# A change to a kernel

A Trainium2 kernel in raw Bass for eight cores. Each change is traced through the code before it is run; then its result is given, and at the end why.

## The inputs

From the reference program:

~~~python
D_MODEL = 1024
BATCH = 4
SEQ = 4096
DEPTH = 1
CHUNK = 64
N_META = 16
Q_BLOCK = 128
D_CONV = 512
CONV_WIDTH = 31
N_HEADS = 8
QK_NOPE = 64
QK_ROPE = 32
V_HEAD = 64
D_ATTN = N_HEADS * V_HEAD
Q_LORA = 384
KV_LORA = 256
ROPE_THETA = 10000.0
D_MIX = D_CONV + D_ATTN
D_IN = 2 * D_CONV + Q_LORA + KV_LORA + QK_ROPE
D_FF = 2816
FFN_CONV_WIDTH = 3
EPS = 1e-6
NEG = -1e30
def setup_inputs(seed: int = 0) -> dict:
    key = jax.random.key(seed)
    ks = jax.random.split(key, 24)
    f32 = jnp.float32
    def nrm(k, shape, scale):
        return jax.random.normal(k, shape, f32) * scale
    def gain(k, shape):
        return 1.0 + 0.02 * jax.random.normal(k, shape, f32)
    L = DEPTH
    return {
        'x': jax.random.normal(ks[0], (BATCH, SEQ, D_MODEL), f32),
        'meta_tokens': nrm(ks[1], (N_META, D_MODEL), 1.0),
        'mix_norm_g': gain(ks[2], (L, D_MODEL)),
        'w_in': nrm(ks[3], (L, D_MODEL, D_IN), D_MODEL ** -0.5),
        'q_norm_g': gain(ks[4], (L, Q_LORA)),
        'w_uq': nrm(ks[5], (L, Q_LORA, N_HEADS * (QK_NOPE + QK_ROPE)), Q_LORA ** -0.5),
        'kv_norm_g': gain(ks[6], (L, KV_LORA)),
        'w_ukv': nrm(ks[7], (L, KV_LORA, N_HEADS * (QK_NOPE + V_HEAD)), KV_LORA ** -0.5),
        'conv_w': nrm(ks[8], (L, CONV_WIDTH, D_CONV), CONV_WIDTH ** -0.5),
        'conv_b': nrm(ks[9], (L, D_CONV), 0.02),
        'conv_ln_g': gain(ks[10], (L, D_CONV)),
        'conv_ln_b': nrm(ks[11], (L, D_CONV), 0.02),
        'conv_out_g': gain(ks[12], (L, D_CONV)),
        'attn_out_g': gain(ks[13], (L, D_ATTN)),
        'w_out': nrm(ks[14], (L, D_MIX, D_MODEL), D_MIX ** -0.5),
        'ffn_norm_g': gain(ks[15], (L, D_MODEL)),
        'w_ffn_up': nrm(ks[16], (L, D_MODEL, 2 * D_FF), D_MODEL ** -0.5),
        'ffn_conv_w': nrm(ks[17], (L, FFN_CONV_WIDTH, 2 * D_FF), FFN_CONV_WIDTH ** -0.5),
        'ffn_conv_b': nrm(ks[18], (L, 2 * D_FF), 0.02),
        'w_ffn_down': nrm(ks[19], (L, D_FF, D_MODEL), D_FF ** -0.5),
        'final_norm_g': gain(ks[20], (D_MODEL,)),
    }
~~~

## The kernel

This version passes the check below. Parts that the changes do not touch are left out, as marked.

~~~python
import numpy as np
import ml_dtypes
from contextlib import ExitStack
import concourse.bass as bass
import concourse.mybir as mybir
from concourse.bass_utils import run_bass_kernel_spmd
F32 = mybir.dt.float32
BF = mybir.dt.bfloat16
AF = mybir.ActivationFunctionType
ALU = mybir.AluOpType
D = 1024
SEG = 512
SEGW = SEG + 2
NQ = 4 * SEGW
HALO = 32
NOWN = 2048
NPRE = 2048
NMETA = 16
NK = NPRE + NMETA + NOWN
KOWN = NPRE + NMETA
# ... lines 21 to 23 left out
V_GOUT = 0
# ... lines 25 to 30 left out
NV = V_FB + 44
# ... lines 32 to 43 left out
    def up(self, name, shape, dt=F32):
        sz = self._size(shape, dt)
        off = self.lo
        self.lo += sz
        assert self.lo <= self.hi, ("SBUF overflow", name, self.lo, self.hi)
        self.n += 1
        return self.nc.alloc_sbuf_tensor_at("%s_%d" % (name, self.n), list(shape), dt, offset=off)
# ... lines 51 to 58 left out
def build():
# ... lines 60 to 62 left out
        return nc.dram_tensor(name, list(shape), dt, kind="ExternalOutput" if out else "ExternalInput")
# ... lines 64 to 87 left out
    h1_d = nc.dram_tensor("h1_spill", [NOWN, D], F32, kind="Internal")
    A = Arena(nc)
# ... lines 90 to 92 left out
    vecs = A.up("vecs", [128, NV])
# ... lines 94 to 102 left out
    ps = es.enter_context(nc.psum_tensor("ps", [128, 8, 512], F32))
    psb = ps.bitcast(BF)
    mark_persist = A.lo
    ckvnT = A.up("ckvnT", [128, 2, NK], BF)
    krotT = A.up("krotT", [32, NK], BF)
    cqnT = A.up("cqnT", [128, 3, NOWN], BF)
    cqnH = A.up("cqnH", [128, 3, 8], BF)
    wuq = A.up("wuq", [128, 3, 8, 128], BF)
    wk = A.up("wk", [128, 2, 512], BF)
    wv = A.up("wv", [128, 2, 512], BF)
    mark_lat = A.lo
    diag = A.up("diag", [128, 4, 31, 128], BF)
    uT = A.up("uT", [128, 4, 4, HALO + SEG], BF)
# ... lines 116 to 131 left out
    A.lo = mark1
# ... lines 133 to 138 left out
    A.lo = mark_lat
    top_hi = A.hi
    KTs = [A.down("KT%d" % i, [128, NK], BF) for i in range(4)]
    QTs = [A.down("QT%d" % i, [128, 4, SEGW], BF) for i in range(4)]
    wout = A.down("wout", [128, 8, D], BF)
    otok = A.down("otok", [128, 16, 512], BF)
    ohal = A.down("ohal", [8, 512], BF)
    Vts = [A.up("Vt%d" % i, [128, 33, 2, 65], BF) for i in range(2)]
    PTs = [A.up("PT%d" % i, [128, 1024], BF) for i in range(3)]
# ... lines 148 to 154 stand in the diff
    gfin = A.up("gfin", [128, D])
    nT2 = A.up("nT2", [128, 8, 4, SEGW], BF)
    wups = [A.up("wup%d" % i, [128, 8, 256], BF) for i in range(4)]
    mark_act = A.lo
    actT = A.up("actT", [128, 22, 4, SEG], BF)
    wdn = A.up("wdn", [128, 22, D], BF)
    A.lo = mark_act
    gffn = A.up("gffn", [128, D])
# ... lines 163 to 168 left out
    A.lo = mark_swT
    accs = [[A.up("acc%d_%d" % (i, z), [128, SEG]) for z in range(2)] for i in range(3)]
    sgs = [A.up("sg%d" % i, [128, SEG]) for i in range(2)]
    A.lo = nT2_lo = mark_persist + 4096
# ... lines 173 to 177 left out
    def sem(name):
        return es.enter_context(nc.semaphore(name))
    B1 = []
    for g in range(4):
        for bi, (r0, nb) in enumerate(blocks_of(512)):
            B1.append((xp_d, g * 512 + r0, nb, r0, g, g * 512 + r0, None, g * 4 + bi, None))
    B1.append((meta_d, 0, NMETA, 0, 4, NPRE, None, 16, None))
    B1.append((xh_d, 0, 128, 0, 5, None, -1, None, 0))
    for g in range(4):
        for bi, (r0, nb) in enumerate(blocks_of(512)):
            B1.append((xw_d, g * 512 + r0, nb, r0, 6 + g, KOWN + g * 512 + r0, g * 512 + r0,
                       17 + g * 4 + bi, 1 + g * 4 + bi))
# ... lines 190 to 192 left out
    for b, blk in enumerate(B1):
        if blk[5] is not None:
            kv_at[b] = len(U1)
            U1.append((b, "kv", sum(u[1] == "kv" for u in U1)))
        if blk[6] is not None:
            q_at[b] = len(U1)
            U1.append((b, "q", sum(u[1] == "q" for u in U1)))
    NU1 = len(U1)
    kv_order = [n for n, u in enumerate(U1) if u[1] == "kv"]
    q_order = [n for n, u in enumerate(U1) if u[1] == "q"]
# ... lines 203 to 205 left out
    for b, blk in enumerate(B1):
        group_last[blk[4]] = b
    GL = []
    for g in range(5, 10):
        ntok = 128 if g == 5 else 512
        for i in range(4):
            GL.append((g, i, g - 6, ntok, group_last[g] + 5 + i))
# ... lines 213 to 268 left out
    def uin(i, k, tap):
        return uT[:, i, :, tap:tap + 2] if k < 0 else uT[:, i, k, 2 + tap:2 + tap + SEG]
    def sw_cols(i, k):
        return swH[:, i, :] if k < 0 else swT[:, i, k * SEG:(k + 1) * SEG]
    END2 = [(s_sw, 20), (s_t2, 20), (s_psq, 5), (s_pcv, 20), (s_sws, 5), (s_csw, 1)]
    def tok_cols(tile, halo, kc, k, r):
        return halo[:, kc, :] if k < 0 else tile[:, kc, k * SEG + r:k * SEG + r + 128]
    s_ropeq = sem("ropeq_loaded")
    s_wst = [sem("wout_staged%d" % i) for i in range(2)]
    s_wout = sem("wout_scaled")
    s_msk = sem("mask_rows_loaded")
    s_mem3 = sem("pool_memsets3")
# ... lines 281 to 297 stand in the diff
                banks += [[(j * 512 + r, 128, 96, j * 4 + r // 128, 0)] for r in range(0, 512, 128)]
                banks += [[(KOWN + j * 512 + r, 128, 96, 17 + j * 4 + r // 128, 0)] for r in range(0, 512, 128)]
            banks += [[(k * 512 + r, 128, 97, k * 4 + r // 128, 0)] for r in range(0, 512, 128)]
            dia = [(KOWN + k * 512 + 128 * d, 128, 105, 17 + k * 4 + d, 128 * d) for d in range(4)]
            banks += [[dia[0]], [dia[1], dia[3]], [(NPRE, NMETA, 96, 16, 0)], [dia[2]]]
            ng = len(banks) // 2
            for gi in range(ng):
                grp = []
                for bk in range(2):
                    c0 = 0
                    for (kc0, nk, K, bi, qo) in banks[2 * gi + bk]:
                        grp.append((kc0, nk, K, bi, qo, bk * 512 + c0))
# ... lines 310 to 315 stand in the diff
        ng = sum(x[0] == "G" for x in us)
        g = 0
        for x in us:
            out.append(x)
            if x[0] == "G":
                g += 1
                while done < len(extra) and done * ng < len(extra) * g:
# ... lines 323 to 379 stand in the diff
    UPU = [(j, k) for j in range(22) for k in range(4)]
    s_gains5 = sem("gains5_loaded")
    s_swr = sem("swish_rstd")
    s_osq = sem("o_squared")
    s_oms = sem("o_means")
    s_orstd = sem("o_rstd")
    s_potr = sem("o_transposed")
    s_oT = sem("oT_copied")
# ... lines 388 to 415 left out
    def sp_program(e):
# ... lines 417 to 419 left out
        for b, (src, row, nb, r0, g, kcol, wcol, ck, cq) in enumerate(B1):
# ... lines 421 to 427 left out
            if b == 2:
                e.dma_start(vecs[:], vecs_d.ap()).then_inc(s_vecs, 16)
# ... lines 430 to 432 left out
        for i in range(4):
            e.dma_start(KTs[i][64:96, :], krotT[:, :]).then_inc(s_msk, 16)
            e.dma_start(KTs[i][96:113, :], maskk_d.ap()).then_inc(s_msk, 16)
            e.dma_start(QTs[i][96:113, :, :].rearrange("p k c -> p (k c)"), maskq_d.ap()).then_inc(s_msk, 16)
        for (s, v) in END2:
            e.wait_ge(s, v)
        e.dma_start(ropeq[64:128, :, :].rearrange("p k c -> p (k c)"), ropeq_d.ap()).then_inc(s_ropeq, 16)
        for n in range(16):
            if n >= 2:
                e.wait_ge(s_wout, n - 1)
            kc, hf = n // 2, n % 2
            e.dma_start(wstage[n % 2][:], wout_d.ap()[:, kc, hf * 512:(hf + 1) * 512]).then_inc(s_wst[n % 2], 16)
# ... lines 445 to 474 left out
    def pool_program(e):
# ... lines 476 to 480 left out
        for kc in range(8):
            e.dma_start(win[:, kc, 0:1024], win_d.ap()[:, kc, 0:1024], max_dma_last_dim=8192).then_inc(s_wglu, 16)
        for kc in range(3):
            e.dma_start(wuq[:, kc, :], wuq_d.ap()[:, kc, :], max_dma_last_dim=8192).then_inc(s_w3, 16)
        for kc in range(2):
            e.dma_start(wk[:, kc, :], wk_d.ap()[:, kc, :], max_dma_last_dim=8192).then_inc(s_w3, 16)
            e.dma_start(wv[:, kc, :], wv_d.ap()[:, kc, :], max_dma_last_dim=8192).then_inc(s_w3, 16)
        e.wait_ge(s_mhalf, 1)
        e.wait_ge(s_mem, 2)
        for t in range(STEPS1):
            b = t - 6
            if 0 <= b < NB1:
                nb = B1[b][2]
                for n in units_of(b):
                    e.wait_ge(s_usq, n + 1)
                    e.tensor_scalar(statu[:nb, 3 * n + 1:3 * n + 2], statu[:nb, 3 * n:3 * n + 1], EPS, None, ALU.add).then_inc(s_ume, 1)
# ... lines 497 to 499 left out
            if 0 <= b < NB1:
                nb = B1[b][2]
                e.wait_ge(s_xsq, b + 1)
                e.tensor_scalar(stat1[:nb, 3 * b + 1:3 * b + 2], stat1[:nb, 3 * b:3 * b + 1], EPS, None, ALU.add).then_inc(s_xme, 1)
# ... lines 504 to 507 left out
        for ti, (k, n) in enumerate(C2):
            e.wait_ge(s_sw, 4 * ti + 4)
            if ti >= 1:
                e.wait_ge(s_psw, ti)
            if k < 0:
                e.tensor_tensor(swsq[:, :, 0:8], swH[:], swH[:], ALU.mult).then_inc(s_sws, 1)
            else:
                e.tensor_tensor(swsq[:], swT[:, :, k * SEG:(k + 1) * SEG], swT[:, :, k * SEG:(k + 1) * SEG], ALU.mult).then_inc(s_sws, 1)
        e.wait_ge(s_csw, 1)
        e.tensor_tensor(statc[:, 2, 0:17], statc[:, 0, 0:17], mhalf[:, 0:1].broadcast_to([128, 17]), ALU.pow).then_inc(s_swr, 1)
        for (s, v) in END2:
# ... lines 519 to 528 stand in the diff
            e.dma_start(wups[j][:], wup_d.ap()[j], max_dma_last_dim=8192).then_inc(s_wup[j], 16)
        for t in range(NF1 + 4):
            n = t
            if n < NF1:
                nb = F1B[n][2]
                e.wait_ge(s_oms, n + 1)
                e.tensor_tensor(statc[:nb, 2, 17 + n:18 + n], statc[:nb, 1, 17 + n:18 + n], mhalf[:nb, 0:1], ALU.pow).then_inc(s_orstd, 1)
            n = t - 3
# ... lines 537 to 551 left out
    def pe_stage1(e):
        e.wait_ge(s_ident, 16)
        glu_at = {gl[4]: m for m, gl in enumerate(GL)}
        for t in range(STEPS1):
            b = t - 7
            if 0 <= b < NB1:
                nb = B1[b][2]
                for n in units_of(b):
                    _, kind, k = U1[n]
# ... lines 561 to 564 left out
                    if kind == "kv":
# ... lines 566 to 572 left out
            if t in glu_at:
                m = glu_at[t]
                g, i, k, ntok, _ = GL[m]
# ... lines 576 to 583 left out
                for kc in range(8):
                    e.matmul(ps[:, 6, 0:ntok], win[:, kc, i * 128:(i + 1) * 128], nT[:, kc, 0:ntok], start=(kc == 0), stop=(kc == 7))
                for kc in range(8):
                    mm = e.matmul(ps[:, 7, 0:ntok], win[:, kc, 512 + i * 128:512 + (i + 1) * 128], nT[:, kc, 0:ntok], start=(kc == 0), stop=(kc == 7))
                mm.then_inc(s_pglu, 1)
            b = t - 5
            if 0 <= b < NB1:
# ... lines 591 to 598 left out
                for n in units_of(b):
                    _, kind, k = U1[n]
                    bank = 4 + n % 2
                    if n >= 2:
                        e.wait_ge(s_lat, n - 1)
                    if kind == "q" and k == 0:
                        e.wait_ge(s_wq, 16)
                    lo, w = (1408, 288) if kind == "kv" else (1024, 384)
                    for kc in range(8):
                        mm = e.matmul(ps[:nb, bank, 0:w], nT[:, kc, r0:r0 + nb], win[:, kc, lo:lo + w], start=(kc == 0), stop=(kc == 7))
                    mm.then_inc(s_plat, 1)
            b = t - 3
            if 0 <= b < NB1:
# ... lines 612 to 618 left out
                for kc in range(8):
                    mm = e.transpose(psb[:, b % 2, kc * 128:kc * 128 + nb], nbs[b % 2][:nb, kc * 128:(kc + 1) * 128], ident[:nb, :nb])
                mm.then_inc(s_ptr, 1)
    def pe_stage2(e):
# ... lines 623 to 625 left out
        for t in range(len(C2) + 2):
            ti = t - 2
            if ti >= 0:
                k, n = C2[ti]
                e.wait_ge(s_sws, ti + 1)
                for b, (r, nb) in enumerate(blocks_of(n)):
                    col = 0 if k < 0 else 1 + k * 4 + b
                    for i in range(4):
                        mm = e.matmul(ps[:nb, 6, col:col + 1], swsq[:, i, r:r + nb], onecol[:, 0:1], start=(ti == 0 and i == 0) or (ti == 1 and b == 0 and i == 0), stop=(i == 3), skip_group_check=True)
                mm.then_inc(s_psw, 1)
# ... lines 636 to 639 left out
            for i in range(4):
# ... lines 641 to 643 left out
                for tap in range(31):
                    mm = e.matmul(ps[:, k % 4, 0:n], diag[:, i, tap, :], uin(i, k0, tap), start=(tap == 0), stop=(tap == 30))
                mm.then_inc(s_pcv, 1)
# ... lines 647 to 649 left out
            for i in range(4):
                mm = e.matmul(ps[:, 4, 0:n], onesm[:], ybf[:, i, 0:n], start=(i == 0), stop=(i == 3))
            mm.then_inc(s_pmean, 1)
            e.wait_ge(s_ysq, 4 * ti + 4)
            if ti >= 1:
                e.wait_ge(s_var, 2 * ti)
            for i in range(4):
                mm = e.matmul(ps[:, 5, 0:n], onesm[:], ysq[:, i, 0:n], start=(i == 0), stop=(i == 3))
            mm.then_inc(s_psq, 1)
    def pe_attention(e):
# ... lines 660 to 737 stand in the diff
        for t in range(NF1 + 4):
            n = t
            if n < NF1:
                nb = F1B[n][2]
                if n >= 1:
                    e.wait_ge(s_oT, n)
                for i in range(4):
                    src = ohal[:, i * 128:(i + 1) * 128] if n == 0 else otok[:, n - 1, i * 128:(i + 1) * 128]
                    mm = e.transpose(psb[:, 7, i * 128:i * 128 + nb], src, ident[:nb, :nb])
                mm.then_inc(s_potr, 1)
            n = t - 2
            if 0 <= n < NF1:
                k, r, nb = F1B[n]
                e.wait_ge(s_oT, n + 1)
                for half in range(2):
                    u = 2 * n + half
                    b0 = 2 * (u % 3)
                    if u >= 3:
                        e.wait_ge(s_h, 2 * (u - 2))
                    for i in range(4):
                        e.matmul(ps[:nb, b0, :], tok_cols(swT, swH, i, k, r), wout[:, i, half * 512:(half + 1) * 512], start=(i == 0), stop=(i == 3))
                    for i in range(4):
                        mm = e.matmul(ps[:nb, b0 + 1, :], oTs[n % 3][:, i, 0:nb], wout[:, 4 + i, half * 512:(half + 1) * 512], start=(i == 0), stop=(i == 3))
                    mm.then_inc(s_pmix, 1)
            n = t - 4
            if 0 <= n < NF1:
# ... lines 764 to 767 left out
                for kc in range(8):
                    mm = e.transpose(psb[:, 6, kc * 128:kc * 128 + nb], n2s[n % 2][:nb, kc * 128:(kc + 1) * 128], ident[:nb, :nb])
                mm.then_inc(s_pn2, 1)
    def pe_up(e):
        e.wait_ge(s_nT2, NF1)
        e.wait_ge(s_h, 4 * NF1)
        for m, (j, k) in enumerate(UPU):
# ... lines 775 to 778 left out
            b0 = 2 * (m % 3)
            for z in range(2):
                for kc in range(8):
                    mm = e.matmul(ps[:, b0 + z, :], wups[j % 4][:, kc, z * 128:(z + 1) * 128], nT2[:, kc, k, 0:SEG], start=(kc == 0), stop=(kc == 7))
            mm.then_inc(s_pup, 1)
            if k == 3:
                for z in range(2):
                    for kc in range(8):
                        mm = e.matmul(ps[:, 6 + z, j * 16:(j + 1) * 16], wups[j % 4][:, kc, z * 128:(z + 1) * 128], nT2[:, kc, :, SEG - 2:SEG + 2],
                                      start=(j == 0 and kc == 0), stop=(kc == 7), skip_group_check=True)
                mm.then_inc(s_pux, 1)
    def pe_down(e):
# ... lines 791 to 794 left out
        for n in range(16):
            b0 = 2 * (n % 4)
# ... lines 797 to 799 left out
            for half in range(2):
                for j in range(22):
                    mm = e.matmul(ps[:, b0 + half, :], actT[:, j, k, r:r + 128], wdn[:, j, half * 512:(half + 1) * 512], start=(j == 0), stop=(j == 21))
            mm.then_inc(s_pdn, 1)
# ... lines 804 to 810 left out
    def act_stage1(e):
        glu_at = {gl[4] + 1: m for m, gl in enumerate(GL)}
        for t in range(STEPS1):
            b = t - 8
            if 0 <= b < NB1:
                nb, kcol, wcol = B1[b][2], B1[b][5], B1[b][6]
                for n in units_of(b):
# ... lines 818 to 823 left out
                    else:
                        if wcol == -1:
                            src = psb[:, tb, 0:384].rearrange("p (k s t) -> p k s t", k=3, s=4)[:, :, :, 30:32]
                            e.activation(cqnH[:].rearrange("p k (s t) -> p k s t", s=4), src, AF.Copy).then_inc(s_latT, 1)
                        else:
                            src = psb[:, tb, 0:384].rearrange("p (k t) -> p k t", k=3)
                            e.activation(cqnT[:, :, wcol:wcol + nb], src, AF.Copy).then_inc(s_latT, 1)
# ... lines 831 to 847 left out
            if 0 <= b < NB1 and not on_dve(b):
# ... lines 849 to 855 left out
                e.activation(nTs[g % 3][:, :, r0:r0 + nb], src, AF.Copy).then_inc(s_nT, 1)
# ... lines 857 to 863 left out
    def act_stage2(e):
# ... lines 865 to 867 left out
        for ti, (k0, n) in enumerate(C2):
            for i in range(4):
# ... lines 870 to 874 left out
                e.activation(y_sb[:, i, 0:n], ps[:, k % 4, 0:n], AF.Identity, bias=vecs[:, V_CB + i:V_CB + i + 1]).then_inc(s_y, 1)
# ... lines 876 to 880 left out
            e.activation(stat[:, 0, 0:n], ps[:, 4, 0:n], AF.Copy).then_inc(s_mean, 1)
            e.activation(stat[:, 1, 0:n], ps[:, 4, 0:n], AF.Square).then_inc(s_m2a, 1)
            e.wait_ge(s_var, 2 * ti + 2)
            e.activation(stat[:, 1, 0:n], stat[:, 1, 0:n], AF.Sqrt).then_inc(s_sq2, 1)
            for i in range(4):
                k = ti * 4 + i
                e.wait_ge(s_t2, k + 1)
                e.activation(sw_cols(i, k0), tmp2[k % 2][:, 0:n], AF.Silu, bias=vecs[:, V_LB + i:V_LB + i + 1],
                             scale=vecs[:, V_LG + i:V_LG + i + 1]).then_inc(s_sw, 1)
    def act_attention(e):
# ... lines 891 to 908 stand in the diff
            kind, h, k, grp, first, last = un
            g = gidx[u]
            b0 = 2 * (slot[u] % 3)
            e.wait_ge(s_qk, g + 1)
            if kind == "H":
                if h >= 1:
                    e.wait_ge(s_pv, pv_halo[h - 1])
                e.activation(PTh[:].rearrange("p b c -> p (b c)")[:, 0:232], ps[:, b0, 0:232], AF.Exp, scale=SCALE).then_inc(s_exp, 1)
            else:
                w = grp[-1][5] + SEG - grp[-1][4]
                nk = max(m[1] for m in grp)
                if g >= 3:
                    e.wait_ge(s_pv, g - 2)
                e.activation(PTs[g % 3][:nk, 0:w], ps[:nk, b0:b0 + 2, :].rearrange("p b c -> p (b c)")[:, 0:w], AF.Exp, scale=SCALE).then_inc(s_exp, 1)
    def act_mix(e):
        for (s, v) in END3:
            e.wait_ge(s, v)
        for t in range(NF1 + 4):
# ... lines 927 to 936 left out
            if 0 <= n < NF1:
# ... lines 938 to 941 left out
                if n == 0:
                    for hh in range(2):
                        n8 = src[:, 4 * hh:4 * hh + 4, 0:8].rearrange("p h (k c) -> p h k c", c=2)
                        if hh == 0:
                            e.activation(nT2[:, 0:4, :, 0:2], n8, AF.Copy)
                        else:
                            e.activation(nT2[:, 4:8, :, 0:2], n8, AF.Copy).then_inc(s_nT2, 1)
                else:
                    e.activation(nT2[:, :, k, 2 + r:2 + r + 128], src[:, :, 0:128], AF.Copy).then_inc(s_nT2, 1)
# ... lines 951 to 957 left out
    def act_up(e):
        e.wait_ge(s_pmix, 2 * NF1)
        for t in range(88 + 3):
            m = t - 1
            if 0 <= m < 88:
# ... lines 963 to 966 left out
                for z in range(2):
                    cc = j + 22 * z
                    e.activation(accs[m % 3][z][:], ps[:, 2 * (m % 3) + z, :], AF.Identity,
                                 bias=vecs[:, V_FB + cc:V_FB + cc + 1], scale=vecs[:, V_FW + cc * 3 + 2:V_FW + cc * 3 + 3]).then_inc(s_acc, 1)
# ... lines 971 to 991 left out
    def dve_stage1(e):
# ... lines 993 to 995 left out
        for t in range(STEPS1):
            if t in glu_at:
                m = glu_at[t]
                g, i, k, ntok, _ = GL[m]
# ... lines 1000 to 1006 left out
            if 0 <= b < NB1:
                nb, ck, cq = B1[b][2], B1[b][7], B1[b][8]
                for n in units_of(b):
                    _, kind, k = U1[n]
                    bank = 4 + n % 2
# ... lines 1012 to 1014 left out
                    if kind == "kv":
# ... lines 1016 to 1027 left out
                        e.tensor_tensor(rtmp[:nb, 3, :], x1, sin, ALU.mult).then_inc(s_rope, 1)
                        e.wait_ge(s_rope, 6 * k + 5)
                        e.tensor_tensor(kr[:nb, 16:32], rtmp[:nb, 2, :], rtmp[:nb, 3, :], ALU.add).then_inc(s_rope, 1)
                        e.scalar_tensor_tensor(latkv[k % 2][:nb, 0:256], ps[:nb, bank, 0:256], statu[:nb, 3 * n + 2:3 * n + 3], gkv[:nb], ALU.mult, ALU.mult).then_inc(s_lat, 1)
                    else:
                        if k >= 2:
                            e.wait_ge(s_pltr, q_order[k - 2] + 1)
                        e.scalar_tensor_tensor(latq[k % 2][:nb, 0:384], ps[:nb, bank, 0:384], statu[:nb, 3 * n + 2:3 * n + 3], gq[:nb], ALU.mult, ALU.mult).then_inc(s_lat, 1)
# ... lines 1036 to 1046 left out
            if 0 <= b < NB1:
# ... lines 1048 to 1053 left out
                e.scalar_tensor_tensor(nbs[b % 2][:nb], xts[b % 3][:nb], stat1[:nb, 3 * b + 2:3 * b + 3], gin[:nb], ALU.mult, ALU.mult).then_inc(s_nb, 1)
            if t >= 3:
                for d in range(5 * (t - 3), min(124, 5 * (t - 2))):
                    i, k = d // 31, d % 31
                    c = V_CW + i * 31 + k
                    e.tensor_scalar(diag[:, i, k, :], ident[:], vecs[:, c:c + 1], None, ALU.mult).then_inc(s_diag, 1)
    def dve_stage2(e):
        for (s, v) in END1:
            e.wait_ge(s, v)
        for ti, (k0, n) in enumerate(C2):
# ... lines 1064 to 1074 left out
            e.tensor_scalar(m2, m2, EPS, None, ALU.add).then_inc(s_var, 1)
# ... lines 1076 to 1078 left out
            for i in range(4):
# ... lines 1080 to 1085 left out
                e.tensor_tensor(t, t, stat[:, 2, 0:n], ALU.mult).then_inc(s_t2, 1)
        e.wait_ge(s_psw, 5)
        e.tensor_scalar(statc[:, 0, 0:17], ps[:, 6, 0:17], 1.0 / 512, EPS, ALU.mult, ALU.add).then_inc(s_csw, 1)
    def dve_attention(e):
        for (s, v) in END2:
            e.wait_ge(s, v)
        for t in range(len(U3) + 5):
            u = t - 4
# ... lines 1094 to 1100 stand in the diff
                    e.reciprocal(rd[0:8, 0:1], ps[0:8, bank, 64:65]).then_inc(s_orc, 1)
                    e.wait_ge(s_orc, n + 1)
                    e.tensor_scalar(ohal[:, h * 64:(h + 1) * 64], ps[0:8, bank, 0:64], rd[0:8, 0:1], None, ALU.mult).then_inc(s_omul, 1)
                else:
                    pv = ps[:, bank, 0:260].rearrange("p (q d) -> p q d", q=4)
                    e.reciprocal(rd[:, :], pv[:, :, 64]).then_inc(s_orc, 1)
# ... lines 1107 to 1146 stand in the diff
        e.wait_ge(s_gains5, 32)
        e.wait_ge(s_swr, 1)
        for t in range(NF1 + 4):
            n = t
            if n < NF1:
                nb = F1B[n][2]
                e.wait_ge(s_potr, n + 1)
                if n >= 3:
# ... lines 1155 to 1157 left out
            if 0 <= n < NF1:
# ... lines 1159 to 1163 left out
                for half in range(2):
                    u = 2 * n + half
                    b0 = 2 * (u % 3)
                    hv = h1s[n % 3][:nb, half * 512:(half + 1) * 512]
                    e.wait_ge(s_pmix, u + 1)
                    e.scalar_tensor_tensor(hv, ps[:nb, b0, :], statc[:nb, 2, n:n + 1], xt5[n % 3][:nb, half * 512:(half + 1) * 512], ALU.mult, ALU.add).then_inc(s_h, 1)
                    e.wait_ge(s_h, 2 * u + 1)
                    e.scalar_tensor_tensor(hv, ps[:nb, b0 + 1, :], statc[:nb, 2, 17 + n:18 + n], hv, ALU.mult, ALU.add).then_inc(s_h, 1)
            n = t - 3
            if 0 <= n < NF1:
# ... lines 1174 to 1177 left out
                e.scalar_tensor_tensor(n2s[n % 2][:nb], h1s[n % 3][:nb], statf[:nb, 3 * n + 2:3 * n + 3], gffn[:nb], ALU.mult, ALU.mult).then_inc(s_n2, 1)
    def dve_up(e):
        for t in range(88 + 3):
            m = t - 1
            if 0 <= m < 88:
                j, k = UPU[m]
                for z in range(2):
                    cc = j + 22 * z
                    ac = accs[m % 3][z][:, 2:SEG]
                    bank = 2 * (m % 3) + z
                    e.wait_ge(s_acc, 2 * m + z + 1)
                    e.scalar_tensor_tensor(ac, ps[:, bank, 1:SEG - 1], vecs[:, V_FW + cc * 3 + 1:V_FW + cc * 3 + 2], ac, ALU.mult, ALU.add).then_inc(s_tap, 1)
                    e.wait_ge(s_tap, 4 * m + 2 * z + 1)
                    e.scalar_tensor_tensor(ac, ps[:, bank, 0:SEG - 2], vecs[:, V_FW + cc * 3:V_FW + cc * 3 + 1], ac, ALU.mult, ALU.add).then_inc(s_tap, 1)
            m = t - 2
            if 0 <= m < 88:
# ... lines 1194 to 1202 left out
                e.tensor_tensor(actT[:, j, k, 0:SEG - 2], sgs[m % 2][:, 0:SEG - 2], accs[m % 3][1][:, 2:SEG], ALU.mult).then_inc(s_act, 1)
        e.wait_ge(s_pux, 22)
        for z in range(2):
            x = ps[:, 6 + z, 0:352].rearrange("p (j k c) -> p j k c", j=22, k=4)
            ck = 6 * z
            for tap in (2, 1, 0):
                wv_ = vecs[:, V_FW + 66 * z:V_FW + 66 * (z + 1)].rearrange("p (j w) -> p j w", w=3)[:, :, tap:tap + 1]
# ... lines 1210 to 1224 left out
    def dve_down(e):
        for t in range(16 + 1):
            n = t
            if n < 16:
                b0 = 2 * (n % 4)
# ... lines 1230 to 1257 left out
def _prep_shared(inp):
# ... lines 1259 to 1262 left out
    vecs = np.zeros((128, NV), np.float32)
# ... lines 1264 to 1367 left out
~~~

## The check

Each version is built for the chip and then run in the instruction-level simulator with its race detector on. The run must end, and the outputs must be finite and agree with the reference within bounds. A version can fail by a data race, a semaphore race, a deadlock, NaN or inf, wrong values, a read of memory that it has not written, or a refusal by the build. The simulator fills memory that was never written with NaN and refuses most reads of bytes that still belong to an earlier tile.

## Change 1, to the kernel above

~~~diff
--- before.py
+++ after.py
@@ -148,7 +148,7 @@
     PTh = A.up("PTh", [128, 33, 8], BF)
     rden = [A.up("rden%d" % i, [128, 4]) for i in range(2)]
     ropeq = A.up("ropeq", [128, 4, SEGW])
-    tq = A.up("tq", [128, 2, 512])
+    tqs = [A.up("tq%d" % i, [128, 2, 512]) for i in range(2)]
     wstage = [A.up("wst%d" % i, [128, 512]) for i in range(2)]
     A.lo = mark_persist
     A.hi = top_hi
@@ -281,17 +281,15 @@
     key_tiles = [(g * 512, 512) for g in range(4)] + [(NPRE, NMETA)] + [(KOWN + g * 512, 512) for g in range(4)]
     v_sets = [list(range(4 * i, 4 * i + 4)) for i in range(4)] + [[16]] + [list(range(17 + 4 * i, 21 + 4 * i)) for i in range(4)]
     v_cols = [kb * 128 for kb in range(16)] + [NPRE] + [KOWN + kb * 128 for kb in range(16)]
-    def key_units(pr, eng):
-        return [("K", pr, c0, n, eng) for (c0, n) in key_tiles]
-    def value_units(pr, eng):
-        return [("V", pr, vs, NMETA if vs == [16] else 128, eng) for vs in v_sets]
-    def query_units(h):
-        return [("Q", h, k, 8 if k < 0 else SEG, "dve") for k in (-1, 0, 1, 2, 3)]
+    def key_unit(pr, c0, eng):
+        return ("K", pr, c0, NMETA if c0 == NPRE else SEG, eng)
+    def value_unit(pr, i):
+        return ("V", pr, v_sets[i], NMETA if i == 4 else 128, "dve")
+    def query_unit(h, k):
+        return ("Q", h, k, 8 if k < 0 else SEG, "dve")
     def attention_units(h):
         us = []
         hb = [(kb * 128, 128, kb) for kb in range(16)] + [(NPRE, NMETA, 16)] + [(KOWN + kb * 128, 128, 17 + kb) for kb in range(12)]
-        us.append(("H", h, -1, hb, True, True))
-        us.append(("E", h, -1))
         for k in range(4):
             banks = []
             for j in range(k):
@@ -310,6 +308,8 @@
                         c0 += SEG - qo
                 us.append(("G", h, k, grp, gi == 0, gi == ng - 1))
             us.append(("E", h, k))
+        us.append(("H", h, -1, hb, True, True))
+        us.append(("E", h, -1))
         return us
     def spread(us, extra):
         out, done = [], 0
@@ -323,57 +323,79 @@
                     out.append(extra[done])
                     done += 1
         return out + extra[done:]
-    U3 = key_units(0, "act") + query_units(0) + value_units(0, "act")
-    for pr in range(4):
-        nxt = []
-        if pr < 3:
-            ku, vu = key_units(pr + 1, "dve"), value_units(pr + 1, "dve")
-            qu = query_units(2 * pr + 2) + query_units(2 * pr + 3)
-            for i in range(10):
-                nxt += ku[i:i + 1] + qu[i:i + 1] + vu[i:i + 1]
-        if pr == 0:
-            U3 += spread(attention_units(0), query_units(1))
-            U3 += spread(attention_units(1), nxt)
+    def slot_units(h, k):
+        return [x for x in attention_units(h) if x[2] == k]
+    def slot_supply(pr, h, k, eng):
+        return [key_unit(pr, k * SEG, eng), query_unit(h, k), key_unit(pr, KOWN + k * SEG, eng), value_unit(pr, k), value_unit(pr, 5 + k)]
+    U3 = slot_supply(0, 0, 0, "act") + [key_unit(0, NPRE, "act"), value_unit(0, 4)]
+    for k in range(3):
+        U3 += spread(slot_units(0, k), slot_supply(0, 0, k + 1, "act"))
+    U3 += spread(slot_units(0, 3), [query_unit(0, -1)] + [query_unit(1, k) for k in (0, 1, 2, 3, -1)])
+    U3 += slot_units(0, -1)
+    for h in range(1, 8):
+        pr = h // 2
+        supply = [query_unit(h + 1, k) for k in (0, 1, 2, 3, -1)] if h < 7 else []
+        ks = [key_unit(pr + 1, c0, "dve") for (c0, n) in key_tiles] if pr < 3 else []
+        vs = [value_unit(pr + 1, i) for i in range(9)] if pr < 3 else []
+        if h == 1:
+            more = [x for pair in zip(ks, vs) for x in pair]
         else:
-            U3 += spread(attention_units(2 * pr) + attention_units(2 * pr + 1), nxt)
-    gidx, eidx, slot, prod = {}, {}, {}, {}
+            more = ks if h % 2 == 0 else vs
+        mixed = []
+        for i in range(max(len(supply), len(more))):
+            mixed += supply[i:i + 1] + more[2 * i:2 * i + 2]
+        mixed += more[2 * max(len(supply), len(more)):]
+        U3 += spread(attention_units(h), mixed)
+    gidx, eidx, slot, nprod_at = {}, {}, {}, {}
     slot_user = []
     last_group_of_head = {}
-    first_unit_of_head = {}
-    n_prod = {"act": 0, "dve": 0}
-    prod_before = {}
-    q_steps = {}
-    nq_steps = 0
+    act_at, kv_at3, q_at3 = {}, {}, {}
+    supply_of = {}
+    bank7 = []
     for u, un in enumerate(U3):
-        prod_before[u] = dict(n_prod)
         if un[0] in ("K", "V", "Q"):
-            n_prod[un[4]] += 1
-            prod[u] = n_prod[un[4]]
-            if un[0] == "Q":
-                q_steps[u] = nq_steps
-                nq_steps += 1
+            nprod_at[u] = len(nprod_at) + 1
+            if un[4] == "act":
+                act_at[u] = len(act_at) + 1
+            elif un[0] == "Q":
+                q_at3[u] = len(q_at3) + 1
+            else:
+                kv_at3[u] = len(kv_at3) + 1
+            for key in ([(un[0], un[1], un[2])] if un[0] != "V" else [("V", un[1], bi) for bi in un[2]]):
+                supply_of[key] = u
+            if un[4] == "dve":
+                bank7.append(u)
         elif un[0] in ("G", "H"):
             gidx[u] = len(gidx)
             last_group_of_head[un[1]] = gidx[u]
-            first_unit_of_head.setdefault(un[1], u)
         else:
             eidx[u] = len(eidx)
-        if un[0] != "E":
+        if un[0] in ("G", "H") or (un[0] == "K" and un[4] == "act"):
             slot[u] = len(slot_user)
             slot_user.append(u)
     NG, NE = len(gidx), len(eidx)
+    bank7_before = {u: bank7[i - 1] for i, u in enumerate(bank7) if i >= 1}
+    def needed(un):
+        _, h, k, grp, first, last = un
+        tiles = {(m[0] // SEG * SEG if m[0] < NPRE else NPRE if m[0] == NPRE else KOWN + (m[0] - KOWN) // SEG * SEG) for m in grp}
+        us = [supply_of[("K", h // 2, c0)] for c0 in tiles] + [supply_of[("Q", h, k)]]
+        return (max([act_at[x] for x in us if x in act_at], default=0), max([kv_at3[x] for x in us if x in kv_at3], default=0),
+                max(q_at3[x] for x in us if x in q_at3))
+    def needed_values(un):
+        return max(kv_at3[supply_of[("V", un[1] // 2, m[2] if un[0] == "H" else m[3])]] for m in un[3])
     pv_halo = [gidx[u] + 1 for u, un in enumerate(U3) if un[0] == "H"]
     s_prod = sem("kvq_product")
     s_pact = sem("kvq_evicted_act")
-    s_pdve = sem("kvq_evicted_dve")
+    s_kvd = sem("kv_evicted_dve")
+    s_qn = sem("q_nope_evicted")
     s_qst = sem("q_rope_parts")
-    nprod_at = {u: i + 1 for i, u in enumerate(sorted(prod))}
+    s_qa = sem("q_rope_added")
     s_qk = sem("scores")
     s_exp = sem("exped")
     s_pv = sem("pv_product")
     s_orc = sem("o_reciprocal")
     s_omul = sem("o_scaled")
-    END3 = [(s_omul, NE), (s_pv, NG), (s_exp, NG), (s_pact, n_prod["act"]), (s_pdve, n_prod["dve"]), (s_wout, 16)]
+    END3 = [(s_omul, NE), (s_pv, NG), (s_exp, NG), (s_pact, len(act_at)), (s_kvd, len(kv_at3)), (s_qn, len(q_at3)), (s_qa, len(q_at3)), (s_wout, 16)]
     F1B = [(-1, 0, 8)] + [(k, r, 128) for k in range(4) for r in range(0, 512, 128)]
     NF1 = len(F1B)
     NSP = [5, 6, 5]
@@ -519,10 +541,28 @@
             e.wait_ge(s, v)
         for i in range(2):
             e.memset(Vts[i][:, :, :, 64:65], 1.0).then_inc(s_mem3, 1)
-        for n in range(16):
-            kc, hf = n // 2, n % 2
-            e.wait_ge(s_wst[n % 2], 16 * (n // 2 + 1))
-            e.tensor_scalar(wout[:, kc, hf * 512:(hf + 1) * 512], wstage[n % 2][:], vecs[:, V_GOUT + kc:V_GOUT + kc + 1], None, ALU.mult).then_inc(s_wout, 1)
+        nw = 0
+        for u in sorted(q_at3):
+            _, h, k, n, eng = U3[u]
+            q = q_at3[u]
+            QT = QTs[h % 4]
+            out = QT[64:96, :, 0:2] if k < 0 else QT[64:96, k, 2:SEGW]
+            parts = [tqs[q % 2][64:96, i, 0:n].rearrange("p (k c) -> p k c", c=2) if k < 0 else tqs[q % 2][64:96, i, :] for i in range(2)]
+            if h >= 4:
+                e.wait_ge(s_qk, last_group_of_head[h - 4] + 1)
+            e.wait_ge(s_qst, 2 * q)
+            if q == 1:
+                e.wait_ge(s_swr, 1)
+                e.wait_ge(s_mem3, 2)
+            if nw >= 1:
+                e.wait_ge(s_wout, nw)
+            e.tensor_tensor(out, parts[0], parts[1], ALU.add).then_inc(s_qa, 1)
+            if q >= 12 and nw < 16:
+                kc, hf = nw // 2, nw % 2
+                e.wait_ge(s_wst[nw % 2], 16 * (nw // 2 + 1))
+                e.wait_ge(s_qa, q)
+                e.tensor_scalar(wout[:, kc, hf * 512:(hf + 1) * 512], wstage[nw % 2][:], vecs[:, V_GOUT + kc:V_GOUT + kc + 1], None, ALU.mult).then_inc(s_wout, 1)
+                nw += 1
         for (s, v) in END3:
             e.wait_ge(s, v)
         for j in range(4):
@@ -660,78 +700,105 @@
         e.wait_ge(s_w3, 16 * 7)
         for (s, v) in END2:
             e.wait_ge(s, v)
+        have = [0, 0, 0, 0]
         for t in range(len(U3) + 4):
+            u = t
+            if u in nprod_at:
+                un = U3[u]
+                if u in slot:
+                    r = slot[u]
+                    bank = 2 * (r % 3)
+                    if r >= 3:
+                        v = slot_user[r - 3]
+                        if v in gidx:
+                            e.wait_ge(s_exp, gidx[v] + 1)
+                        else:
+                            e.wait_ge(s_pact, act_at[v])
+                else:
+                    bank = 7
+                    if u in bank7_before:
+                        v = bank7_before[u]
+                        if v in q_at3:
+                            e.wait_ge(s_qn, q_at3[v])
+                        else:
+                            e.wait_ge(s_kvd, kv_at3[v])
+                if un[0] == "K":
+                    _, pr, c0, n, eng = un
+                    for kc in range(2):
+                        mm = e.matmul(ps[:, bank, 0:n], wk[:, kc, pr * 128:(pr + 1) * 128], ckvnT[:, kc, c0:c0 + n], start=(kc == 0), stop=(kc == 1))
+                    mm.then_inc(s_prod, 1)
+                elif un[0] == "V":
+                    _, pr, vs, nk, eng = un
+                    for i, bi in enumerate(vs):
+                        for kc in range(2):
+                            mm = e.matmul(ps[:nk, bank, i * 128:(i + 1) * 128], ckvnT[:, kc, v_cols[bi]:v_cols[bi] + nk], wv[:, kc, pr * 128:(pr + 1) * 128],
+                                          start=(i == 0 and kc == 0), stop=(kc == 1), skip_group_check=True)
+                    mm.then_inc(s_prod, 1)
+                else:
+                    _, h, k, n, eng = un
+                    for kc in range(3):
+                        qin = cqnH[:, kc, :] if k < 0 else cqnT[:, kc, k * SEG:(k + 1) * SEG]
+                        mm = e.matmul(ps[:, bank, 0:n], wuq[:, kc, h, :], qin, start=(kc == 0), stop=(kc == 2))
+                    mm.then_inc(s_prod, 1)
+            elif u in gidx:
+                r = slot[u]
+                b0 = 2 * (r % 3)
+                if r >= 3:
+                    v = slot_user[r - 3]
+                    if v in gidx:
+                        e.wait_ge(s_exp, gidx[v] + 1)
+                    else:
+                        e.wait_ge(s_pact, act_at[v])
+                kind, h, k, grp, first, last = U3[u]
+                KT, QT = KTs[h % 4], QTs[h % 4]
+                na, nkv, nq = needed(U3[u])
+                if na > have[0]:
+                    e.wait_ge(s_pact, na)
+                    have[0] = na
+                if nkv > have[1]:
+                    e.wait_ge(s_kvd, nkv)
+                    have[1] = nkv
+                if nq > have[2]:
+                    e.wait_ge(s_qn, nq)
+                    e.wait_ge(s_qa, nq)
+                    have[2] = nq
+                if gidx[u] == 0:
+                    e.wait_ge(s_msk, 16 * 12)
+                if kind == "H":
+                    for i, (kc0, nk, bi) in enumerate(grp):
+                        mm = e.matmul(ps[:nk, b0, bi * 8:bi * 8 + 8], KT[0:113, kc0:kc0 + nk], QT[0:113, :, 0:2],
+                                      start=(i == 0), stop=(i == len(grp) - 1), skip_group_check=True)
+                else:
+                    for i, (kc0, nk, K, bi, qo, pc) in enumerate(grp):
+                        bk, c0 = b0 + pc // 512, pc % 512
+                        mm = e.matmul(ps[:nk, bk, c0:c0 + SEG - qo], KT[0:K, kc0:kc0 + nk], QT[0:K, k, 2 + qo:SEGW],
+                                      start=(c0 == 0), stop=True, skip_group_check=True)
+                mm.then_inc(s_qk, 1)
             u = t - 3
             if u in gidx:
                 kind, h, k, grp, first, last = U3[u]
                 g = gidx[u]
                 n = sum(1 for x in eidx if x < u)
                 Vt = Vts[h // 2 % 2]
-                bank = 6 + n % 2
                 e.wait_ge(s_exp, g + 1)
                 if g == 0:
                     e.wait_ge(s_mem3, 2)
-                if first and n >= 2:
-                    e.wait_ge(s_omul, n - 1)
+                nv = needed_values(U3[u])
+                if nv > have[3]:
+                    e.wait_ge(s_kvd, nv)
+                    have[3] = nv
+                if first and n >= 1:
+                    e.wait_ge(s_omul, n)
                 if kind == "H":
                     for i, (kc0, nk, bi) in enumerate(grp):
-                        mm = e.matmul(ps[0:8, bank, 0:65], PTh[:nk, bi, :], Vt[:nk, bi, h % 2, :], start=(i == 0), stop=(i == len(grp) - 1))
+                        mm = e.matmul(ps[0:8, 6, 0:65], PTh[:nk, bi, :], Vt[:nk, bi, h % 2, :], start=(i == 0), stop=(i == len(grp) - 1))
                 else:
                     for i, (kc0, nk, K, bi, qo, pc) in enumerate(grp):
                         for qb in range(qo // 128, 4):
                             p0 = pc + qb * 128 - qo
-                            mm = e.matmul(ps[:, bank, qb * 65:(qb + 1) * 65], PTs[g % 3][:nk, p0:p0 + 128], Vt[:nk, bi, h % 2, :],
+                            mm = e.matmul(ps[:, 6, qb * 65:(qb + 1) * 65], PTs[g % 3][:nk, p0:p0 + 128], Vt[:nk, bi, h % 2, :],
                                           start=(first and i == 0 and qb == 0), stop=(last and i == len(grp) - 1 and qb == 3), skip_group_check=True)
                 mm.then_inc(s_pv, 1)
-            u = t
-            if u in slot:
-                r = slot[u]
-                b0 = 2 * (r % 3)
-                if r >= 3:
-                    v = slot_user[r - 3]
-                    if v in gidx:
-                        e.wait_ge(s_exp, gidx[v] + 1)
-                    elif U3[v][4] == "act":
-                        e.wait_ge(s_pact, prod[v])
-                    else:
-                        e.wait_ge(s_pdve, prod[v])
-                kind = U3[u][0]
-                if kind == "K":
-                    _, pr, c0, n, eng = U3[u]
-                    for kc in range(2):
-                        mm = e.matmul(ps[:, b0, 0:n], wk[:, kc, pr * 128:(pr + 1) * 128], ckvnT[:, kc, c0:c0 + n], start=(kc == 0), stop=(kc == 1))
-                    mm.then_inc(s_prod, 1)
-                elif kind == "V":
-                    _, pr, vs, nk, eng = U3[u]
-                    for i, bi in enumerate(vs):
-                        for kc in range(2):
-                            mm = e.matmul(ps[:nk, b0, i * 128:(i + 1) * 128], ckvnT[:, kc, v_cols[bi]:v_cols[bi] + nk], wv[:, kc, pr * 128:(pr + 1) * 128],
-                                          start=(i == 0 and kc == 0), stop=(kc == 1), skip_group_check=True)
-                    mm.then_inc(s_prod, 1)
-                elif kind == "Q":
-                    _, h, k, n, eng = U3[u]
-                    for kc in range(3):
-                        qin = cqnH[:, kc, :] if k < 0 else cqnT[:, kc, k * SEG:(k + 1) * SEG]
-                        mm = e.matmul(ps[:, b0, 0:n], wuq[:, kc, h, :], qin, start=(kc == 0), stop=(kc == 2))
-                    mm.then_inc(s_prod, 1)
-                else:
-                    kind, h, k, grp, first, last = U3[u]
-                    KT, QT = KTs[h % 4], QTs[h % 4]
-                    if u == first_unit_of_head[h]:
-                        e.wait_ge(s_pact, prod_before[u]["act"])
-                        e.wait_ge(s_pdve, prod_before[u]["dve"])
-                        if h == 0:
-                            e.wait_ge(s_msk, 16 * 12)
-                    if kind == "H":
-                        for i, (kc0, nk, bi) in enumerate(grp):
-                            mm = e.matmul(ps[:nk, b0, bi * 8:bi * 8 + 8], KT[0:113, kc0:kc0 + nk], QT[0:113, :, 0:2],
-                                          start=(i == 0), stop=(i == len(grp) - 1), skip_group_check=True)
-                    else:
-                        for i, (kc0, nk, K, bi, qo, pc) in enumerate(grp):
-                            bk, c0 = b0 + pc // 512, pc % 512
-                            mm = e.matmul(ps[:nk, bk, c0:c0 + SEG - qo], KT[0:K, kc0:kc0 + nk], QT[0:K, k, 2 + qo:SEGW],
-                                          start=(c0 == 0), stop=True, skip_group_check=True)
-                    mm.then_inc(s_qk, 1)
     def pe_mix(e):
         for (s, v) in END3:
             e.wait_ge(s, v)
@@ -891,18 +958,12 @@
         for (s, v) in END2:
             e.wait_ge(s, v)
         for u, un in enumerate(U3):
-            if un[0] in ("K", "V") and un[4] == "act":
-                b0 = 2 * (slot[u] % 3)
+            if u in act_at:
+                _, pr, c0, n, eng = un
                 e.wait_ge(s_prod, nprod_at[u])
-                if un[0] == "K":
-                    _, pr, c0, n, eng = un
-                    for i in range(2):
-                        ev = e.activation(KTs[2 * pr % 4 + i][0:64, c0:c0 + n], ps[64 * i:64 * i + 64, b0, 0:n], AF.Copy)
-                    ev.then_inc(s_pact, 1)
-                else:
-                    _, pr, vs, nk, eng = un
-                    e.activation(Vts[pr % 2][:nk, vs[0]:vs[0] + len(vs), :, 0:64],
-                                 ps[:nk, b0, 0:128 * len(vs)].rearrange("p (b h d) -> p b h d", h=2, d=64), AF.Copy).then_inc(s_pact, 1)
+                for i in range(2):
+                    ev = e.activation(KTs[2 * pr % 4 + i][0:64, c0:c0 + n], ps[64 * i:64 * i + 64, 2 * (slot[u] % 3), 0:n], AF.Copy)
+                ev.then_inc(s_pact, 1)
                 continue
             if un[0] not in ("G", "H"):
                 continue
@@ -1094,7 +1155,7 @@
             if u in eidx:
                 _, h, k = U3[u]
                 n = eidx[u]
-                bank = 6 + n % 2
+                bank = 6
                 rd = rden[n % 2]
                 e.wait_ge(s_pv, sum(1 for x in gidx if x < u))
                 if k < 0:
@@ -1107,40 +1168,40 @@
                     e.wait_ge(s_orc, n + 1)
                     e.tensor_tensor(otok[:, 4 * k:4 * k + 4, h * 64:(h + 1) * 64], pv[:, :, 0:64], rd[:, :].unsqueeze(2).broadcast_to([128, 4, 64]), ALU.mult).then_inc(s_omul, 1)
             u = t - 1
-            if u in prod and U3[u][4] == "dve":
-                kind = U3[u][0]
-                b0 = 2 * (slot[u] % 3)
-                pr = U3[u][1] // 2 if kind == "Q" else U3[u][1]
+            if u in kv_at3 or u in q_at3:
+                un = U3[u]
+                pr = un[1] // 2 if un[0] == "Q" else un[1]
                 e.wait_ge(s_prod, nprod_at[u])
                 if pr >= 2:
                     e.wait_ge(s_qk, last_group_of_head[2 * pr - 3] + 1)
-                if kind == "K":
-                    _, pr, c0, n, eng = U3[u]
+                if un[0] == "K":
+                    _, pr, c0, n, eng = un
                     for i in range(2):
-                        ev = e.tensor_copy(KTs[2 * pr % 4 + i][0:64, c0:c0 + n], ps[64 * i:64 * i + 64, b0, 0:n])
-                    ev.then_inc(s_pdve, 1)
-                elif kind == "V":
-                    _, pr, vs, nk, eng = U3[u]
+                        ev = e.tensor_copy(KTs[2 * pr % 4 + i][0:64, c0:c0 + n], ps[64 * i:64 * i + 64, 7, 0:n])
+                    ev.then_inc(s_kvd, 1)
+                elif un[0] == "V":
+                    _, pr, vs, nk, eng = un
                     if pr >= 2:
                         e.wait_ge(s_pv, last_group_of_head[2 * pr - 3] + 1)
                     e.tensor_copy(Vts[pr % 2][:nk, vs[0]:vs[0] + len(vs), :, 0:64],
-                                  ps[:nk, b0, 0:128 * len(vs)].rearrange("p (b h d) -> p b h d", h=2, d=64)).then_inc(s_pdve, 1)
+                                  ps[:nk, 7, 0:128 * len(vs)].rearrange("p (b h d) -> p b h d", h=2, d=64)).then_inc(s_kvd, 1)
                 else:
-                    _, h, k, n, eng = U3[u]
-                    q = q_steps[u]
-                    if q == 0:
+                    _, h, k, n, eng = un
+                    q = q_at3[u]
+                    tq = tqs[q % 2]
+                    QT = QTs[h % 4]
+                    if q == 1:
                         e.wait_ge(s_ropeq, 16)
-                    def cols(ap):
-                        return ap[:, :, 0:2] if k < 0 else ap[:, k, 2:SEGW]
-                    def flat(ap):
-                        return ap.rearrange("p (k c) -> p k c", c=2) if k < 0 else ap
-                    if q >= 1:
-                        e.wait_ge(s_pdve, prod[u] - 1)
-                    e.tensor_tensor(flat(tq[64:96, 0, 0:n]), flat(ps[64:96, b0, 0:n]), cols(ropeq[64:96]), ALU.mult).then_inc(s_qst, 1)
-                    e.tensor_tensor(flat(tq[64:96, 1, 0:n]), flat(ps[96:128, b0, 0:n]), cols(ropeq[96:128]), ALU.mult).then_inc(s_qst, 1)
-                    e.tensor_copy(cols(QTs[h % 4][0:64]), flat(ps[0:64, b0, 0:n]))
-                    e.wait_ge(s_qst, 2 * q + 2)
-                    e.tensor_tensor(cols(QTs[h % 4][64:96]), flat(tq[64:96, 0, 0:n]), flat(tq[64:96, 1, 0:n]), ALU.add).then_inc(s_pdve, 1)
+                    if q >= 3:
+                        e.wait_ge(s_qa, q - 2)
+                    if k < 0:
+                        e.tensor_tensor(tq[64:96, 0, 0:8].rearrange("p (k c) -> p k c", c=2), ps[64:96, 7, 0:8].rearrange("p (k c) -> p k c", c=2), ropeq[64:96, :, 0:2], ALU.mult).then_inc(s_qst, 1)
+                        e.tensor_tensor(tq[64:96, 1, 0:8].rearrange("p (k c) -> p k c", c=2), ps[96:128, 7, 0:8].rearrange("p (k c) -> p k c", c=2), ropeq[96:128, :, 0:2], ALU.mult).then_inc(s_qst, 1)
+                        e.tensor_copy(QT[0:64, :, 0:2], ps[0:64, 7, 0:8].rearrange("p (k c) -> p k c", c=2)).then_inc(s_qn, 1)
+                    else:
+                        e.tensor_tensor(tq[64:96, 0, :], ps[64:96, 7, :], ropeq[64:96, k, 2:SEGW], ALU.mult).then_inc(s_qst, 1)
+                        e.tensor_tensor(tq[64:96, 1, :], ps[96:128, 7, :], ropeq[96:128, k, 2:SEGW], ALU.mult).then_inc(s_qst, 1)
+                        e.tensor_copy(QT[0:64, k, 2:SEGW], ps[0:64, 7, :]).then_inc(s_qn, 1)
     def dve_mix(e):
         for (s, v) in END3:
             e.wait_ge(s, v)
~~~

### Trace

1. The hunks in order.
 - Arena: `tq` becomes `tqs` ([128,2,512] F32, twice).
 - Unit builders: single-unit helpers; V and Q are always "dve"; H and its E move to the end of a head.
 - U3: head 0 is fed slot by slot; later heads are supplied during the head before.
 - Indices: `act_at`, `kv_at3`, `q_at3`, `supply_of`, `bank7`, `needed`. Only G, H and "act" K units take slots (banks 0-5).
 - Semaphores: `s_kvd`, `s_qn`, `s_qa` replace `s_pdve`; END3 follows.
 - Pool: adds the rope halves into QT[64:96] and interleaves the wout scaling.
 - PE: scores and products come before PV; the "dve" products use bank 7, PV uses bank 6.
 - ACT: evicts only K of pair 0.
 - DVE: evicts bank 7; E reads bank 6.

2. Space. `tqs` adds 2·512·4 = 4096 bytes per partition. The printed stage-3 tiles sum to about 47,250 (latents), 44,400 (up) and 83,100 (down). The persistent tiles, the swish tiles and the arena limit are in left-out lines, so the total cannot be formed; the growth is small. The SBUF page gives about 208 KiB usable on trn2, and the printed sum is about 171 KiB.

3. Supply order for head 0. Does each group find its inputs earlier in U3? The list opens with K(0), Q(0,0), K(KOWN), V set 0, V set 5, meta K, meta V. Slot 0 has prefix blocks 0-3, four diagonals and meta: 8 banks, 4 groups, all covered. `spread` puts the five slot-1 units among those four groups; at g=4 the condition is `done*4 < 20`, so all five are out before slot 1. Q(0,-1) comes during slot 3, before `slot_units(0, -1)`. H reads 16 prefix blocks, meta and 12 own blocks, all supplied.

4. Later heads. h=1 carries K and V of pair 1; h=2 K of pair 2, h=3 V of pair 2; h=4 K and h=5 V of pair 3. Five Q units of head h+1 ride in head h. The `more` slices of two over at least five rounds carry 9, and the h=1 tail carries the remainder of its 18. `spread` returns `out + extra[done:]`, so nothing is lost. Every `supply_of` key is therefore defined before use. `needed` maps a block to its tile, for example KOWN+640 to KOWN+512, which is a `key_tiles` start; meta maps to NPRE.

5. Slots and banks 0-5. K(0) r=0 bank 0, K(KOWN) r=1 bank 2, meta K r=2 bank 4, first G r=3 banks 0-1. That G waits `s_pact >= act_at[K(0)] = 1`. Two extras follow: K(512) takes r=4 (bank 2) after `s_pact` 2, and Q goes to bank 7. G1 takes r=5 (banks 4,5), K own takes r=6 (bank 0) after `s_exp` of G0, G2 takes r=7 and G3 r=8 (banks 4,5). G3 holds 16 meta rows in bank 4, yet Exp reads 128 rows. Are rows 16-127 written? G1 wrote all 512 columns on 128 rows of bank 4, so the stale values are finite. PV then uses `PTs[..][:nk]` with nk=16, so they never reach an output.

6. Bank 7. The writer of unit u waits for the eviction of the previous user: `s_qn` at `q_at3[v]`, or `s_kvd` at `kv_at3[v]`. For Q, three DVE instructions read bank 7 and only the last increments `s_qn`. Does that cover the two multiplies? The PSUM page calls VectorE's queue strict FIFO, and engine-attached updates fire on completion; the multiplies precede the copy on that queue and read the same bank. Covered. K likewise increments on the second of its two copies.

7. Bank 6 is now single. The first PV of a slot waits `s_omul >= n`, with n the number of E units before it. E unit n-1 increments `s_omul` after its last read of the bank, and E starts after `s_pv` equals all earlier groups. Slot 0: n=0, no wait, and END2's `s_csw` covers the stage-2 read. Slot 1: n=1, waits 1. Accumulation starts only at `first and i == 0 and qb == 0`, which clears the bank once; nothing else with a start enters bank 6 inside a slot.

8. Deadlock from the reordering. PE at step t issues u=t, then PV of t-3. DVE at step t does E of t-4, then evicts t-1.
 - PE at step u may need eviction u-1, at DVE step u, behind E of u-4. That E needs PV of groups up to u-5, issued at PE step u-2 or earlier. Closed.
 - First PV of group u, at PE step u+3, needs E at e<=u-1, at DVE step e+4<=u+3; evictions ahead of it are units <=e+2<=u+1, issued before; its PVs are at step e+2 or earlier. Closed.
 - ACT's exp of group g needs PV of g-3, at PE step u(g-3)+3 <= u(g). A K eviction behind that exp is needed only at a later step. Closed.
 - The last E is u=len-1 at t=len+3, inside `len(U3) + 5`; the last PV is inside `len(U3) + 4`.

9. Buffer reuse across heads. KTs[0..1] for pair 2: DVE waits `last_group_of_head[1] + 1` on `s_qk`; head 1's last group is now its H, so all reads are covered. Vts[0] for pair 2 also waits `s_pv` for the same group. QTs[0] for head 4: DVE waits past head 1, Pool waits `last_group_of_head[0] + 1`. Those groups are earlier in U3 than the products, so none blocks. PTh: ACT waits `pv_halo[h - 1]`.

10. The rope path. DVE writes `tqs[q % 2]` and increments `s_qst` twice; Pool waits `s_qst >= 2q`, adds, increments `s_qa`. At q=3 DVE waits `s_qa >= 1`, whose add read tqs[1]; q=40 waits 38, the last tqs[0] user. Columns agree: 8 regrouped as (4,2) for k<0, otherwise 512 against `2:SEGW`. Operands are SBUF only, both inputs at partition 64, so the GpSimd ban on PSUM is kept. PE waits both `s_qn` and `s_qa`, covering rows 0-63 and 64-95.

11. The wout scaling. 40 Q units exist; q=12 to 27 carries nw=0 to 15, so `s_wout` reaches 16. SP loads n>=2 after `s_wout >= n-1`, and Pool waits `16*(nw//2+1)` on the right staging semaphore. No cycle: the first two loads need no scaling. Pool waits `s_swr` and `s_mem3` at q=1, both its own earlier increments.

12. Removed waits. The `first_unit_of_head` waits give way to `needed` on each group; `have` only skips values already passed, and each count rises on one engine's in-order queue. The V wait moves to PV: `needed_values` with `m[3]` for G and `m[2]` for H, the block index in each tuple. `s_msk` 192 stays at gidx 0. Each new semaphore has one incrementing engine.

13. Weighing. No printed line yields a fault. The riskiest new access is Pool's read of `tqs` against the DVE rewrite two units later, closed by `e.wait_ge(s_qa, q - 2)`. Next is bank 6, closed by `e.wait_ge(s_omul, n)`. The residue is the unseen arena total and unseen uses of removed names. The forecast is a pass.

Verdict before the run: it passes the check (chance of passing: 87 in 100).

### Result

The version passed the check. It also gave the right result on a Trainium2 chip.

## Why change 1 passed

A near version failed with a data race:

~~~text
RaceCondition: Serialization hazard (Pool instruction with Q7 core 4 reading SBUF partitions 64-79 then Pool instruction with Q7 core 0 reading SBUF partitions 64-79): the earlier instruction is Pool instruction #198 and engine Pool is only synchronized with Pool instructions through #197 when the current instruction issues; two Q7 cores both reading, or both writing, the same 16 SBUF partitions at the same time can corrupt data and hang the Pool engine (seen on trn2 hardware). Make the Pool engine wait for the earlier instruction's completion before it issues the current one.
Earlier instruction:
[cut]
~~~

From that version to this one:

~~~diff
--- before.py
+++ after.py
@@ -552,8 +552,14 @@
                 e.wait_ge(s_qk, last_group_of_head[h - 4] + 1)
             e.wait_ge(s_qst, 2 * q)
+            if q == 1:
+                e.wait_ge(s_swr, 1)
+                e.wait_ge(s_mem3, 2)
+            if nw >= 1:
+                e.wait_ge(s_wout, nw)
             e.tensor_tensor(out, parts[0], parts[1], ALU.add).then_inc(s_qa, 1)
             if q >= 12 and nw < 16:
                 kc, hf = nw // 2, nw % 2
                 e.wait_ge(s_wst[nw % 2], 16 * (nw // 2 + 1))
+                e.wait_ge(s_qa, q)
                 e.tensor_scalar(wout[:, kc, hf * 512:(hf + 1) * 512], wstage[nw % 2][:], vecs[:, V_GOUT + kc:V_GOUT + kc + 1], None, ALU.mult).then_inc(s_wout, 1)
                 nw += 1
~~~

The likeliest place to break is the Pool loop. Its add works on partitions 64-95, while the earlier `ALU.pow` on `statc`, the `Vts` memsets and the `wout` scaling all start at partition 0. Pool counts its Q7 cores from the operand's start partition, so partitions 64-79 belong to core 4 in a start-0 instruction and to core 0 in the add.

The rule comes from the message: two Q7 cores both reading, or both writing, the same 16 partitions need a completion wait between them. The GPSIMD page adds that consecutive Pool instructions are no barrier.

The near version lacks the four waits of its diff. Its message has core 4 reading 64-79 in #198, then core 0. The pair is likely the `pow` and the first add: memsets do not read, and Pool's END2 wait for 5 on `s_sws` fits "through #197". Here `e.wait_ge(s_swr, 1)` separates them, and `e.wait_ge(s_mem3, 2)` separates the memsets' writes from the add's. `e.wait_ge(s_wout, nw)` and `e.wait_ge(s_qa, q)` order scaling and add both ways; those pairs without waits were not run. Before the change, the printed Pool loop held only start-0 instructions.

The trace in hindsight. No step decided the real risk. Step 11 mentions "Pool waits `s_swr` and `s_mem3` at q=1" without saying what they guard, and step 13 ranks "Pool's read of `tqs`" riskiest, when the add beside start-0 Pool work was.

Step 4 is false: "the h=1 tail carries the remainder of its 18". The loop makes max(5, 18) = 18 rounds, the first nine take all 18, and the tail is empty.

Step 7 is false: "Accumulation starts only at `first and i == 0 and qb == 0`". H starts bank 6 with `start=(i == 0)`.

Steps 2 and 13 left the arena total open, resting on left-out lines; the result settles that it fits and that no removed name is still used.

To carry over. When a change puts a Pool compute instruction with a nonzero start partition among start-0 ones, check that a Pool completion wait separates each pair sharing partitions, even where both only read or only write.
